# A change to a kernel

A Trainium2 kernel in raw Bass. Each change is traced through the code before it is run; then its result is given, and at the end why.

## The inputs

From the reference program:

~~~python
D_MODEL = 1024
BATCH = 1
SEQ = 1024
DEPTH = 1
HEAD_DIM = 64
SWA_Q_HEADS = 8
SWA_KV_HEADS = 2
SWA_GROUP = SWA_Q_HEADS // SWA_KV_HEADS
WINDOW = 128
SWA_BLOCK = 128
DIFF_HEADS = 4
DIFF_QBLOCK = 128
ROPE_THETA = 10000.0
N_EXPERTS = 32
TOP_K = 4
D_FF = D_MODEL
SWIGLU_LIMIT = 7.0
SWIGLU_ALPHA = 1.702
MOE_BLOCK = 128
RMS_EPS = 1e-5
SWA_Q_W = SWA_Q_HEADS * HEAD_DIM
SWA_KV_W = SWA_KV_HEADS * HEAD_DIM
DIFF_QK_W = DIFF_HEADS * 2 * HEAD_DIM
DIFF_V_W = DIFF_HEADS * 2 * HEAD_DIM
IN_SPLITS = (SWA_Q_W, SWA_KV_W, SWA_KV_W, DIFF_QK_W, DIFF_QK_W, DIFF_V_W, D_MODEL, D_MODEL)
IN_WIDTH = sum(IN_SPLITS)
kernel_name = "hybrid_swa_sink_diffattn_gated_moe"
_drawn_inputs = setup_inputs
def setup_inputs(seed: int = 0) -> dict:
    key = jax.random.key(seed)
    ks = jax.random.split(key, 22)
    n = lambda k, shape, s: jax.random.normal(k, shape, jnp.float32) * s
    L, D, E, F = DEPTH, D_MODEL, N_EXPERTS, D_FF
    return {
        "x": n(ks[0], (BATCH, SEQ, D), 1.0),
        "attn_norm_g": 1.0 + n(ks[1], (L, D), 0.01),
        "w_in": n(ks[2], (L, D, IN_WIDTH), D ** -0.5),
        "b_in": n(ks[3], (L, IN_WIDTH), 0.02),
        "swa_sinks": n(ks[4], (L, SWA_Q_HEADS), 0.5),
        "diff_lambda_q1": n(ks[5], (L, HEAD_DIM), 0.1),
        "diff_lambda_k1": n(ks[6], (L, HEAD_DIM), 0.1),
        "diff_lambda_q2": n(ks[7], (L, HEAD_DIM), 0.1),
        "diff_lambda_k2": n(ks[8], (L, HEAD_DIM), 0.1),
        "diff_subln_g": 1.0 + n(ks[9], (L, 2 * HEAD_DIM), 0.01),
        "w_swa_out": n(ks[10], (L, SWA_Q_W, D), SWA_Q_W ** -0.5),
        "w_diff_out": n(ks[11], (L, DIFF_V_W, D), DIFF_V_W ** -0.5),
        "w_o": n(ks[12], (L, D, D), D ** -0.5),
        "ffn_norm_g": 1.0 + n(ks[13], (L, D), 0.01),
        "router_w": n(ks[14], (L, D, E), D ** -0.5),
        "router_b": n(ks[15], (L, E), 0.01),
        "w1": n(ks[16], (L, E, D, 2 * F), D ** -0.5),
        "b1": n(ks[17], (L, E, 2 * F), 0.01),
        "w2": n(ks[18], (L, E, F, D), F ** -0.5),
        "b2": n(ks[19], (L, E, D), 0.01),
        "final_norm_g": 1.0 + n(ks[20], (D,), 0.01),
    }
def setup_inputs(seed=0):
    import zlib
    import numpy as np
    out = dict(_drawn_inputs(seed))
    spreads = {}
    factors = {'swa_sinks': 7.391,
     'diff_lambda_q1': 29.08,
     'diff_subln_g': 7.894,
     'b1': 8.0,
     'b2': 46.537,
     'final_norm_g': 200.0,
     'ffn_norm_g': 2.922,
     'router_b': 8.872}
    for name, (base, spread) in spreads.items():
        noise = np.random.default_rng([zlib.crc32(name.encode()), seed]).standard_normal(out[name].shape)
        drawn = base * np.exp(spread * noise) if base else spread * noise
        out[name] = __import__('jax').numpy.asarray(drawn.astype(out[name].dtype))
    for name, factor in factors.items():
        out[name] = (out[name] * factor).astype(out[name].dtype)
    return out
~~~

## The kernel

This version passes the check below. Parts that the changes do not touch are left out, as marked.

~~~python
import numpy as np
from contextlib import ExitStack
import concourse.bass as bass
from concourse import mybir
F32 = mybir.dt.float32
BF16 = mybir.dt.bfloat16
I32 = mybir.dt.int32
U32 = mybir.dt.uint32
ALU = mybir.AluOpType
ACT = mybir.ActivationFunctionType
AX = mybir.AxisListType
P = 128
D = 1024
S = 1024
NT = S // P
KD = D // P
# ... lines 17 to 19 left out
NEXP, TOPK = 32, 4
FF = 1024
EPS = 1e-5
ATT_SCALE = HD ** -0.5
# ... lines 24 to 35 left out
    before = np.where(k > q, 0.0, NEG).astype(np.float32)
# ... lines 37 to 45 left out
def keys_of(unit):
    kind, i, _ = unit
    if kind == "diff":
        return list(range(i + 1))
    return [i - 1, i] if i else [0]
def program(nc, a, debug=None):
    with ExitStack() as kept:
# ... lines 53 to 61 stand in the diff
    ctx = ExitStack()
    with ctx:
        def sb(name, shape, dt=F32):
            return ctx.enter_context(nc.sbuf_tensor(name, shape, dt))
        def sem(name):
            return ctx.enter_context(nc.semaphore(name))
        pair = [ctx.enter_context(nc.psum_tensor(f"pair{i}", [P, 1024], F32)) for i in range(2)]
        bank = [pair[i // 2][:, 512 * (i % 2):512 * (i % 2 + 1)] for i in range(4)]
        bank += [ctx.enter_context(nc.psum_tensor(f"bank{i}", [P, 512], F32))[:, :] for i in range(4, 8)]
        ident, causal, band = tabs_s[:, 0:P], tabs_s[:, 2 * P:3 * P], tabs_s[:, P:3 * P]
# ... lines 72 to 90 left out
        reg_p = reg_r[:, 0:8192]
        reg_w = reg_r[:, 8192:16384]
        reg_kv = reg_r[:, 16384:]
        reg_g = sb("reg_g", [P, 2048])
        hT = reg_h[:, :].rearrange("p (k n) -> p k n", k=KD)
        x2 = reg_h[:, :].rearrange("p (t n) -> p t n", t=NT)
# ... lines 97 to 119 left out
        early_in, late_in = sem("early_in"), sem("late_in")
        x_in = [sem("x_in0"), sem("x_in1")]
        rms_ready = sem("rms_ready")
        h_ready = sem("h_ready")
        h_turned = sem("h_turned")
        hT_act, hT_dve = sem("hT_act"), sem("hT_dve")
        w_in_s = [sem("w_in0"), sem("w_in1")]
        proj_done, proj_taken = sem("proj_done"), sem("proj_taken")
        rope_ready, rope_turned, qk_stored = sem("rope_ready"), sem("rope_turned"), sem("qk_stored")
        lam_dot, lam_exp = sem("lam_dot"), sem("lam_exp")
        score_ready, max_ready, exp_ready = sem("score_ready"), sem("max_ready"), sem("exp_ready")
        mix_ready, p_turned = sem("mix_ready"), sem("p_turned")
        pT_act, pT_dve = sem("pT_act"), sem("pT_dve")
        pv_ready, o_taken = sem("pv_ready"), sem("o_taken")
        subln_rms, subln_done = sem("subln_rms"), sem("subln_done")
        o_turned, oaT_ready, obT_ready = sem("o_turned"), sem("oaT_ready"), sem("obT_ready")
# ... lines 136 to 142 stand in the diff
        NPROJ = len(CHUNKS) * NT
        block = ctx.enter_context(nc.Block())
        @block.sync
        def _(sp):
            sp.dma_start(tabs_s[:, :], tabs_d).then_inc(early_in, 16)
            sp.dma_start(g1_b, a["attn_norm_g"][0].partition_broadcast(P)).then_inc(early_in, 16)
# ... lines 149 to 167 left out
            with nc.allow_non_contiguous_dma(reason="2048 gate biases, one for a partition"):
# ... lines 169 to 188 left out
            sp.dma_start(w_sd[:, 1, :, :], a["w_diff_out"][0].rearrange("(j p) n -> p j n", p=P)).then_inc(wsd_in, 16)
            for g in range(2, 4):
                load_gate(g)
            sp.dma_start(wo_s, a["w_o"][0].rearrange("(k p) n -> p k n", p=P)).then_inc(wo_in, 16)
            for g in range(4, 2 * KD):
# ... lines 194 to 200 stand in the diff
                act.wait_ge(x_in[t % 2], 16 * (t // 2 + 1))
                act.activation(junk, xin[t % 2], ACT.Square, accum_out=ss1[:, t:t + 1])
                act.drain()
                act.activation(rms1[:, t:t + 1], ss1[:, t:t + 1], ACT.Sqrt, bias=eps_c, scale=1.0 / D).then_inc(rms_ready, 1)
            def store_h(t):
                act.wait_ge(h_turned, 2 * t + 1)
                act.activation(hT[:, 0:4, t * P:(t + 1) * P], bank[4 + 2 * (t % 2)][:, :].rearrange("p (k n) -> p k n", k=4),
                               ACT.Copy).then_inc(hT_act, 1)
            act.wait_ge(lam_dot, 1)
            def store_qk(n):
# ... lines 211 to 214 left out
                if c == 1:
                    act.activation(kaT[:, blk], b[:, 0:P], ACT.Copy).then_inc(qk_stored, 1)
                else:
                    dst = {0: qaT, 2: qbT, 3: kbT}[c]
                    act.activation(dst[:, :, blk], b[:, :].rearrange("p (j n) -> p j n", j=4), ACT.Copy).then_inc(qk_stored, 1)
            for t in range(NT + 1):
                if t < NT:
                    norm_rms(t)
# ... lines 223 to 229 left out
            act.activation(lam_e, lam_s, ACT.Exp).then_inc(lam_exp, 1)
            def exps(u):
                kind, i, j = UNITS[u]
                n = len(keys_of(UNITS[u])) * P
                for c in range(2):
# ... lines 235 to 238 left out
                    act.activation(probs[u % 2][c][:, 0:n], pair[c][:, 0:n], ACT.Exp, bias=nm[:, s:s + 1],
                                   scale=ATT_SCALE, accum_out=lsum[:, s:s + 1]).then_inc(exp_ready, 1)
                    if kind == "swa":
                        head = j + 4 * c
                        act.activation(sink_e[:, s:s + 1], sinks[:, head:head + 1], ACT.Exp, bias=nm[:, s:s + 1]).then_inc(exp_ready, 1)
            def store_p(u):
# ... lines 245 to 250 left out
                act.activation(pT[u % 2][:, 0:w], bank[4][:, 0:w], ACT.Copy).then_inc(pT_act, 1)
# ... lines 252 to 258 left out
            act.activation(rmsb, ssb, ACT.Sqrt, bias=eps_c, scale=1.0 / (2 * HD)).then_inc(subln_rms, 1)
            for i in range(NT):
                act.wait_ge(o_turned, 2 * i + 1)
                act.activation(qaT[:, :, i * P:(i + 1) * P], bank[2 * (i % 2)][:, :].rearrange("p (j n) -> p j n", j=4),
                               ACT.Copy).then_inc(oaT_ready, 1)
            for s in range(4 * KD):
# ... lines 265 to 268 left out
                act.activation(sg[(s // 2) % 2][br], bank[br][:, :], ACT.Sigmoid,
                               bias=gate_bias[:, 8 * br + d:8 * br + d + 1]).then_inc(gate_sig, 1)
        @block.vector
        def _(dve):
            dve.memset(eps_c, EPS).then_inc(lam_dot, 1)
            def norm(t):
# ... lines 275 to 279 left out
                dve.scalar_tensor_tensor(out=hn[t % 2], in0=xin[t % 2], scalar=rstd1[:, t:t + 1], in1=g1_b,
                                         op0=ALU.mult, op1=ALU.mult).then_inc(h_ready, 1)
# ... lines 282 to 285 left out
            def bias_and_rope(n):
# ... lines 287 to 304 left out
                for h in range(2):
                    dve.tensor_tensor(rv[:, :, h, :], xv[:, :, 1 - h, :],
                                      sv[:, h, :].unsqueeze(1).to_broadcast([P, heads, HD // 2]), ALU.mult)
                dve.drain()
                dve.tensor_tensor(x[:, 0:w].rearrange("p (h e) -> p h e", h=heads), x[:, 0:w].rearrange("p (h e) -> p h e", h=heads),
                                  cos_s[:, t, :].unsqueeze(1).to_broadcast([P, heads, HD]), ALU.mult)
# ... lines 311 to 330 left out
            for n in range(2):
                dve.tensor_tensor_reduce(junk_o[:, n * HD:(n + 1) * HD], lamv[:, 2 * n * HD:(2 * n + 1) * HD],
                                         lamv[:, (2 * n + 1) * HD:(2 * n + 2) * HD], 1.0, 0.0, ALU.mult, ALU.add,
                                         lam_s[:, n:n + 1]).then_inc(lam_dot, 1)
            dve.tensor_scalar(neg_sinks, sinks, -1.0, None, ALU.mult)
            dve.tensor_scalar(subln[:, :], subln[:, :], 1.0 - LAM_INIT, None, ALU.mult)
# ... lines 337 to 340 left out
            def maxima(u):
                kind, i, j = UNITS[u]
                keys = keys_of(UNITS[u])
                for c in range(2):
# ... lines 345 to 353 left out
                    if kind == "swa":
                        head = j + 4 * c
                        dve.tensor_scalar(nm[:, s:s + 1], mx[:, s:s + 1], -ATT_SCALE, neg_sinks[:, head:head + 1],
                                          ALU.mult, ALU.min).then_inc(max_ready, 1)
                    elif n > masked:
                        dve.tensor_scalar(nm[:, s:s + 1], mx[:, s:s + 1], coef[:, c:c + 1], -ATT_SCALE, ALU.max, ALU.mult).then_inc(max_ready, 1)
                    else:
                        dve.tensor_scalar(nm[:, s:s + 1], mx[:, s:s + 1], -ATT_SCALE, None, ALU.mult).then_inc(max_ready, 1)
            def exp_count(u):
                return 2 * u + 2 * units_before("swa", u)
            def mix(u):
# ... lines 365 to 376 left out
                dve.scalar_tensor_tensor(out=coef[:, 0:1], in0=lsum[:, s:s + 1], scalar=neg_lam, in1=r[:, 1:2],
                                         op0=ALU.mult, op1=ALU.mult)
                dve.drain()
                pr = probs[u % 2]
                dve.scalar_tensor_tensor(out=pr[0][:, 0:n], in0=pr[1][:, 0:n], scalar=coef[:, 0:1], in1=pr[0][:, 0:n],
                                         op0=ALU.mult, op1=ALU.add).then_inc(mix_ready, 1)
# ... lines 383 to 391 left out
            def finish(u):
# ... lines 393 to 396 left out
                if kind == "swa":
                    for c in range(2):
                        ins = dve.tensor_scalar(oan[:, i, j, c * HD:(c + 1) * HD], o[:, c * HD:(c + 1) * HD], r[:, c:c + 1], None, ALU.mult)
                    ins.then_inc(o_taken, 1)
                else:
                    dve.tensor_scalar(obn[:, i, j, :], o[:, 0:P], r[:, 0:1], None, ALU.mult)
                    dve.drain()
                    dve.tensor_tensor_reduce(junk_o, obn[:, i, j, :], obn[:, i, j, :], 1.0, 0.0, ALU.mult, ALU.add,
# ... lines 405 to 417 left out
            for i in range(NT):
                o = obn[:, i, :, :]
                dve.tensor_tensor(o, o, rstdb[:, 4 * i:4 * i + 4].unsqueeze(2).to_broadcast([P, 4, P]), ALU.mult)
                dve.drain()
                dve.tensor_tensor(o, o, subln[:, :].unsqueeze(1).to_broadcast([P, 4, P]), ALU.mult).then_inc(subln_done, 1)
# ... lines 423 to 430 left out
            for m in range(2 * KD):
                d, half = m // 2, m % 2
                for br in range(2):
# ... lines 434 to 436 left out
                    ins = dve.tensor_tensor(g, g, bank[2 + br + 2 * (m % 2)], ALU.mult)
# ... lines 438 to 440 left out
        def _(pe):
# ... lines 442 to 499 left out
            def turn_p(u):
# ... lines 501 to 515 left out
                if ins is None:
                    pe.drain()
                    pe.sem_inc(p_turned, 1)
# ... lines 519 to 582 left out
                        pe.wait_ge(mix_done, m - 1)
                    oT = (qaT, qbT)[br]
                    for j in range(4):
                        ins = pe.matmul(bank[2 + br + 2 * (m % 2)], w_sd[:, br, j, d * P:(d + 1) * P], oT[:, j, tok],
                                        start=(j == 0), stop=(j == 3))
                    ins.then_inc(y_ready, 1)
# ... lines 589 to 595 stand in the diff
ROWS = S + CAP
PIECES = 4
PC = FF // PIECES
SWIGLU_LIMIT, SWIGLU_ALPHA = 7.0, 1.702
def expert_constants():
    p = np.arange(P)
    f = np.zeros((P, 640), np.float32)
    f[:, 0:CAP] = np.arange(CAP)[None, :]
    f[:, 384:387] = S + p[:, None] + P * np.arange(CT)[None, :]
    f[:CANDS, 387] = CAP * (1 + p[:CANDS] // NEXP)
# ... lines 606 to 609 left out
    b = np.zeros((P, 256 + 8 * 6 + 1), np.float32)
    b[:, 0:128] = (p[:, None] < p[None, :])
    b[:, 128:256] = 1.0
    g = b[:, 256:304].reshape(P, 8, 6)
    g[:, :, 0] = np.arange(8)[None, :]
    g[:, :, 1] = p[:, None]
# ... lines 616 to 622 stand in the diff
    ident = tabs_s[:, 0:P]
    xn_d = nc.dram_tensor("xn_rows", [ROWS, D], F32, kind="Internal").ap()
    acc_d = nc.dram_tensor("acc_rows", [ROWS, D], F32, kind="Internal").ap()
    with ExitStack() as ctx:
        def sb(name, shape, dt=F32):
            return ctx.enter_context(nc.sbuf_tensor(name, shape, dt))
        def sem(name):
            return ctx.enter_context(nc.semaphore(name))
        bank = [ctx.enter_context(nc.psum_tensor(f"xbank{i}", [P, 512], F32)) for i in range(8)]
        x2 = reg_h[:, :].rearrange("p (t n) -> p t n", t=NT)
        w1r = reg_r[:, 0:16384].rearrange("p (q k h c) -> p q k h c", q=PIECES, k=KD, h=2)
        w2r = reg_r[:, 16384:].rearrange("p (q k c) -> p q k c", q=PIECES, k=KD)
        mixT = reg_r[:, 8192:16384].rearrange("p (k n) -> p k n", k=KD)
        wo_s = reg_r[:, 16384:].rearrange("p (k n) -> p k n", k=KD)
        xg = sb("xg", [P, CT, D])
        xT = sb("xT", [P, KD, CAP])
        actT = sb("actT", [P, KD, CAP])
        yT = sb("yT", [P, KD, CAP])
        yrow = sb("yrow", [P, CT, D])
# ... lines 642 to 650 left out
        onehot = sb("onehot", [P, NT, CAP], BF16)
        at = 0
        gl = [reg_h[:, at + n * CAP:at + (n + 1) * CAP] for n in range(2)]
        ul = [reg_h[:, at + (2 + n) * CAP:at + (3 + n) * CAP] for n in range(2)]
        sg = [reg_h[:, at + (4 + n) * CAP:at + (5 + n) * CAP] for n in range(2)]
        xgf, xTf, actf, yTf, yrf = (v[:, :, :].rearrange("p a b -> p (a b)") for v in (xg, xT, actT, yT, yrow))
# ... lines 657 to 668 left out
        hot = yrf[:, 512:640].rearrange("p (k e) -> p k e", k=TOPK)
# ... lines 670 to 676 left out
        iota_s = fcs[:, 0:CAP]
# ... lines 678 to 682 left out
        gcur = bcs[:, 256:304].rearrange("p (t v) -> p t v", t=NT)
# ... lines 684 to 686 left out
        top = sm[:, 32:96].rearrange("p (t k) -> p t k", t=NT)
        topi = sm[:, 96:160].bitcast(U32).rearrange("p (t k) -> p t k", t=NT)
        topf = sm[:, 160:192].rearrange("p (t k) -> p t k", t=NT)
        ex = sm[:, 192:224].rearrange("p (t k) -> p t k", t=NT)
        ntop, exs, rexs = sm[:, 224:232], sm[:, 232:240], sm[:, 240:248]
# ... lines 692 to 697 left out
        idxs, gates_s = sm[:, 336:339].bitcast(I32), sm[:, 340:343]
        ss3, rms3, rstd3 = sm[:, 352:360], sm[:, 360:368], sm[:, 368:376]
        spare = sm[0:1, 384:400]
        route_in, xn_out, acc_out, zero_out = sem("route_in"), [sem("xn_out0"), sem("xn_out1")], sem("acc_out"), sem("zero_out")
        setup, order_in = sem("setup"), sem("order_in")
        rms2_ready, xn_ready, xn_turned, xnT_act, xnT_dve = (sem(n) for n in ("rms2_ready", "xn_ready", "xn_turned", "xnT_act", "xnT_dve"))
        logits_done, logits_taken, top_ready, ex_ready, mask_ready = (sem(n) for n in ("logits_done", "logits_taken", "top_ready", "ex_ready", "mask_ready"))
        count_done, flag_ready, pos_done, cand_ready, list_done, list_ready = (
            sem(n) for n in ("count_done", "flag_ready", "pos_done", "cand_ready", "list_done", "list_ready"))
        gt_done, gt_taken, b2_done, acc_ready = (sem(n) for n in ("gt_done", "gt_taken", "b2_done", "acc_ready"))
        b1_turned, b1_taken = sem("b1_turned"), sem("b1_taken")
        w1_in = [sem(f"w1_in{q}") for q in range(PIECES)]
        w2_in = [sem(f"w2_in{q}") for q in range(PIECES)]
        o_proj, x2_done = sem("o_proj"), sem("x2_done")
        hot_ready, slots_done, slots_ready = sem("hot_ready"), sem("slots_done"), sem("slots_ready")
        rows_in, waits_taken = sem("rows_in"), sem("waits_taken")
        x_turned, xT_act, xT_dve = sem("x_turned"), sem("xT_act"), sem("xT_dve")
        up_done, up_taken, gate_ready, sig_ready, act_ready = (sem(n) for n in ("up_done", "up_taken", "gate_min", "sig_ready", "act_ready"))
        down_done, down_taken = sem("down_done"), sem("down_taken")
        y_turned, yrow_act, yrow_dve, sslots_ready, rows_added = (
            sem(n) for n in ("y_turned", "yrow_act", "yrow_dve", "sslots_ready", "rows_added"))
        f_g = sem("f_g")
        f_in, f_rms, f_ready, f_out = [sem(f"f_in{t}") for t in range(NT)], sem("f_rms"), sem("f_ready"), sem("f_out")
        fin = [v[:, n * D:(n + 1) * D] for v in (xgf, xTf, actf) for n in range(3)][:NT]
        fin_g, fin_junk = yTf[:, 0:D], yrf[:, 0:D]
        def by_slots(eng, count, body):
# ... lines 724 to 732 left out
            choose(VARIANTS)
# ... lines 734 to 741 left out
        def item(eng, what, i):
            return eng.value_load(listi[0:1, what, bass.ds(i, 1)], min_val=0, max_val=(NEXP - 1, CAP)[what])
# ... lines 744 to 749 left out
        block = ctx.enter_context(nc.Block())
# ... lines 751 to 799 left out
        def _(pool):
# ... lines 801 to 805 left out
            def gather(i_next, n):
                def rows(tiles):
                    pool.wait_ge(slots_ready, i_next + 1)
                    if not (isinstance(i_next, int) and i_next == 0):
                        pool.wait_ge(x_turned, CT * 2 * i_next)
# ... lines 811 to 817 left out
            def scatter(i, n):
                def rows(tiles):
                    pool.wait_ge(sslots_ready, i + 1)
                    pool.wait_ge(yrow_act, CT * (i + 1) + 1)
                    pool.wait_ge(yrow_dve, CT * (i + 1) + 1)
                    take_waits(2 * i + 3)
                    for m in range(tiles):
                        pool.indirect_dma_start(out=acc_d, out_offset=bass.IndirectOffsetOnAxis(ap=idxs[:, m:m + 1].bitcast(U32), axis=0),
                                                in_=yrow[:, m, :], in_offset=None, compute_op=ALU.add).then_inc(rows_added, 16)
# ... lines 827 to 837 left out
            with pool.Fori(0, EXTRA) as i:
                with pool.If(i < n_items):
                    n_now, n_next = item(pool, 1, i), item(pool, 1, i + 2)
                    gather(i + 2, n_next)
                    scatter(i, n_now)
        @block.scalar
        def _(act):
            act.wait_ge(setup, 1)
            def norm_rms(t):
                act.wait_ge(x2_done, 2 * (t + 1))
                act.activation(junk, x2[:, t, :], ACT.Square, accum_out=ss2[:, t:t + 1])
                act.drain()
                act.activation(rms2[:, t:t + 1], ss2[:, t:t + 1], ACT.Sqrt, bias=eps_c, scale=1.0 / D).then_inc(rms2_ready, 1)
            def store_xn(t):
                act.wait_ge(xn_turned, 2 * t + 1)
# ... lines 853 to 866 stand in the diff
            act.activation(gT[:, 0:512], bank[4][0:NEXP, :], ACT.Copy)
            act.activation(gT[:, 512:1024], bank[5][0:NEXP, :], ACT.Copy).then_inc(gt_taken, 1)
            def turn_x(i_next, n):
# ... lines 870 to 878 stand in the diff
                    for f in range(KD):
                        act.wait_ge(gate_ready, i * KD + (f + 1))
                        act.activation(sg[f % 2][:, 0:nv], gl[f % 2][:, 0:nv], ACT.Sigmoid, scale=SWIGLU_ALPHA).then_inc(sig_ready, 1)
                by_slots(act, n, body)
            def store_y(i, n):
                def body(nv):
                    for d in range(KD):
                        act.wait_ge(down_done, i * KD + (d + 1))
                        act.activation(yT[:, d, 0:nv], bank[4 + d % 2][:, 0:nv], ACT.Copy).then_inc(down_taken, 1)
                by_slots(act, n, body)
            def weigh_y(i, n):
                def tiles(nt):
# ... lines 891 to 899 stand in the diff
            turn_x(0, item(act, 1, 0))
            with act.Fori(0, EXTRA) as i:
                with act.If(i < n_items):
                    n_now, n_next = item(act, 1, i), item(act, 1, i + 1)
                    sigmoids(i, n_now)
                    turn_x(i + 1, n_next)
                    store_y(i, n_now)
                    weigh_y(i, n_now)
            for t in range(NT):
                act.wait_ge(f_in[t], 16)
                act.activation(fin_junk, fin[t], ACT.Square, accum_out=ss3[:, t:t + 1])
                act.drain()
                act.activation(rms3[:, t:t + 1], ss3[:, t:t + 1], ACT.Sqrt, bias=eps_c, scale=1.0 / D).then_inc(f_rms, 1)
        @block.vector
        def _(dve):
            dve.memset(eps_c, EPS).then_inc(setup, 1)
            dve.memset(zero, 0.0).then_inc(setup, 1)
# ... lines 917 to 922 stand in the diff
                    dve.tensor_tensor(v, v, bank[2 + half][:, :], ALU.add).then_inc(x2_done, 1)
            def norm(t):
                dve.wait_ge(rms2_ready, t + 1)
                dve.reciprocal(rstd2[:, t:t + 1], rms2[:, t:t + 1])
                dve.drain()
# ... lines 928 to 930 left out
                dve.scalar_tensor_tensor(out=xn[t % 2], in0=x2[:, t, :], scalar=rstd2[:, t:t + 1], in1=g2_b,
                                         op0=ALU.mult, op1=ALU.mult).then_inc(xn_ready, 1)
            def store_xn(t):
                dve.wait_ge(xn_turned, 2 * t + 2)
                if t >= 2:
                    dve.wait_ge(logits_done, t - 1)
                dve.tensor_copy(xnT[t % 2][:, 4:8, :], bank[5 + 2 * (t % 2)][:, :].rearrange("p (k n) -> p k n", k=4)).then_inc(xnT_dve, 1)
            def best(t):
# ... lines 939 to 941 left out
                dve.max(top[:, t, :], lg[:, t, :])
                dve.drain()
                dve.max_index(topi[:, t, :], top[:, t, :], lg[:, t, :])
                dve.tensor_scalar(ntop[:, t:t + 1], top[:, t, 0:1], -1.0, None, ALU.mult)
                dve.drain()
                dve.tensor_copy(topf[:, t, :], topi[:, t, 0:TOPK]).then_inc(top_ready, 1)
            def gate(t):
                dve.wait_ge(ex_ready, t + 1)
                dve.reciprocal(rexs[:, t:t + 1], exs[:, t:t + 1])
                dve.drain()
                dve.tensor_scalar(ex[:, t, :], ex[:, t, :], rexs[:, t:t + 1], None, ALU.mult)
                for k in range(TOPK):
                    dve.tensor_scalar(hot[:, k, :], iota_e, topf[:, t, k:k + 1], None, ALU.is_equal)
                dve.drain()
                dve.tensor_tensor(maskf[:, t, :], hot[:, 0, :], hot[:, 1, :], ALU.add)
                dve.tensor_scalar(gates[:, t, :], hot[:, 0, :], ex[:, t, 0:1], None, ALU.mult)
                for k in range(1, TOPK):
                    dve.drain()
                    if k >= 2:
                        dve.tensor_tensor(maskf[:, t, :], maskf[:, t, :], hot[:, k, :], ALU.add)
                    dve.scalar_tensor_tensor(out=gates[:, t, :], in0=hot[:, k, :], scalar=ex[:, t, k:k + 1], in1=gates[:, t, :],
                                             op0=ALU.mult, op1=ALU.add)
# ... lines 964 to 980 stand in the diff
            dve.tensor_tensor(gres, gv, gparts[:, :, :, 0], ALU.subtract)
            dve.drain()
            dve.tensor_copy(gparts[:, :, :, 1], gres)
            dve.drain()
            dve.tensor_tensor(gres2, gres, gparts[:, :, :, 1], ALU.subtract)
# ... lines 986 to 991 left out
            dve.tensor_tensor(rv, rv, maskf, ALU.mult)
# ... lines 993 to 997 left out
            dve.tensor_scalar(lists[:, 1, 0:NEXP], bank[2][:, 256:256 + NEXP], float(CAP), None, ALU.min)
# ... lines 999 to 1001 left out
            dve.tensor_scalar(cand_v[0:CANDS, 0, :], ones_f[0:CANDS, :], cand_exp, None, ALU.mult)
            dve.tensor_scalar(cand_v[0:CANDS, 2, :], ones_f[0:CANDS, :], cand_first, None, ALU.mult)
            dve.tensor_scalar(cand_n, cand_n, cand_first, float(CAP), ALU.subtract, ALU.min)
            dve.drain()
            dve.tensor_scalar(cand_v[0:CANDS, 1, :], ones_f[0:CANDS, :], cand_n, None, ALU.mult).then_inc(flag_ready, 1)
# ... lines 1007 to 1010 left out
            dve.tensor_scalar(cand_hot[0:CANDS, :], iota_e[0:CANDS, 0:NLIST - NEXP], cand_pos, cand_flag, ALU.is_equal, ALU.mult).then_inc(cand_ready, 1)
# ... lines 1012 to 1015 left out
            def slots(i_next, cond=None):
                e = item(dve, 0, i_next)
                dve.tensor_copy(rk0, rankm[:, bass.ds(e, 1), :].rearrange("p o t -> p (o t)"))
                dve.tensor_copy(basec, lists[:, 2, bass.ds(i_next, 1)])
                dve.tensor_copy(gcur[:, :, 3:6], gparts[:, bass.ds(e, 1), :, :].rearrange("p o t v -> p (o t) v"))
                dve.drain()
                dve.tensor_scalar(rk, rk0, basec, None, ALU.subtract)
                dve.drain()
                for t in range(NT):
                    ins = dve.tensor_scalar(onehot[:, t, :], iota_s, rk[:, t:t + 1], None, ALU.is_equal)
# ... lines 1026 to 1032 stand in the diff
                dve.drain()
                dve.tensor_tensor(padf, padf, unused_row, ALU.mult)
                dve.tensor_tensor(idxf, idxf, v[:, :, 1], ALU.add)
                dve.tensor_tensor(gateg, gateg, v[:, :, 4], ALU.add)
                dve.drain()
                dve.tensor_tensor(gateg, gateg, v[:, :, 5], ALU.add)
                dve.tensor_tensor(idxf, idxf, padf, ALU.add)
                dve.drain()
                if not (isinstance(i_next, int) and i_next == 0):
                    dve.wait_ge(rows_in, 16 * CT * i_next)
                dve.tensor_copy(idxg, idxf).then_inc(slots_ready, 1)
            def turn_x(i_next, n):
# ... lines 1045 to 1053 stand in the diff
                    for f in range(KD):
                        b = 2 * (f % 2)
                        g, u, s = gl[f % 2][:, 0:nv], ul[f % 2][:, 0:nv], sg[f % 2][:, 0:nv]
                        dve.wait_ge(up_done, i * KD + (f + 1))
                        dve.tensor_scalar(g, bank[b][:, 0:nv], b1c[:, f:f + 1], SWIGLU_LIMIT, ALU.add, ALU.min).then_inc(gate_ready, 1)
                        dve.tensor_scalar(u, bank[b + 1][:, 0:nv], b1c[:, KD + f:KD + f + 1], SWIGLU_LIMIT, ALU.add, ALU.min).then_inc(up_taken, 1)
# ... lines 1060 to 1062 left out
                        dve.wait_ge(sig_ready, i * KD + (f + 1))
                        dve.tensor_tensor(u, u, g, ALU.mult)
                        dve.drain()
                        dve.tensor_tensor(actT[:, f, 0:nv], u, s, ALU.mult).then_inc(act_ready, 1)
                by_slots(dve, n, body)
            def weigh_y(i, n):
# ... lines 1069 to 1077 stand in the diff
                dve.tensor_copy(b1c, b1T[:, bass.ds(e, 1), :].rearrange("p o f -> p (o f)"))
                dve.drain()
            def pass_on():
                dve.tensor_copy(idxa, idxg)
                dve.tensor_copy(gatea, gateg)
                dve.drain()
            def keep_slots(i):
                dve.wait_ge(rows_added, 16 * CT * i + 16)
                dve.tensor_copy(idxs, idxa)
                dve.tensor_copy(gates_s, gatea).then_inc(sslots_ready, 1)
                dve.drain()
            n_items = items(dve)
            dve.sem_inc(yrow_dve, 1)
            slots(0)
# ... lines 1092 to 1097 left out
            turn_x(0, item(dve, 1, 0))
            dve.wait_ge(zero_out, 32 * CT)
            dve.memset(yT[:, :, :], 0.0)
            pass_on()
            slots(1)
            read_slots(1)
            dve.wait_ge(b1_taken, 1)
            bias(0)
            dve.wait_ge(acc_out, 16 * NT)
# ... lines 1107 to 1119 stand in the diff
                dve.wait_ge(f_rms, t + 1)
                dve.reciprocal(rstd3[:, t:t + 1], rms3[:, t:t + 1])
                dve.drain()
                dve.scalar_tensor_tensor(out=fin[t], in0=fin[t], scalar=rstd3[:, t:t + 1], in1=fin_g,
                                         op0=ALU.mult, op1=ALU.mult).then_inc(f_ready, 1)
        @block.tensor
        def _(pe):
# ... lines 1127 to 1180 left out
            w = NLIST - NEXP
            for v in range(3):
                ins = pe.matmul(bank[1][:, v * w:(v + 1) * w], cand_v[0:CANDS, v, :], cand_hot[0:CANDS, :], start=True, stop=True)
            ins.then_inc(list_done, 1)
            def slots(i_next):
# ... lines 1186 to 1192 stand in the diff
                pe.wait_ge(rows_in, (i_next + 1) * 16 * CT)
                def tiles(nt):
                    for m in range(nt):
                        if m == 1 and not isinstance(i_next, int):
                            pe.wait_ge(up_taken, i_next * KD - 1)
                        if m == 2:
                            pe.wait_ge(xT_act, i_next * CT + 1)
                            pe.wait_ge(xT_dve, i_next * CT + 1)
# ... lines 1201 to 1215 stand in the diff
                        if c == 0:
                            pe.wait_ge(w1_in[q], (i + 1) * 32)
                        b = 2 * (f % 2)
                        if f >= 2:
                            pe.wait_ge(up_taken, i * KD + (f - 1))
                        for h in range(2):
                            for k in range(KD):
                                ins = pe.matmul(bank[b + h][:, 0:nv], w1r[:, q, k, h, c:c + P], xT[:, k, 0:nv], start=(k == 0), stop=(k == KD - 1))
                        ins.then_inc(up_done, 1)
# ... lines 1225 to 1230 stand in the diff
                        if c == 0:
                            pe.wait_ge(w2_in[q], (i + 1) * 16)
                        if d >= 2:
                            pe.wait_ge(down_taken, i * KD + (d - 1))
                        for k in range(KD):
                            ins = pe.matmul(bank[4 + d % 2][:, 0:nv], w2r[:, q, k, c:c + P], actT[:, k, 0:nv], start=(k == 0), stop=(k == KD - 1))
                        ins.then_inc(down_done, 1)
                by_slots(pe, n, body)
            def turn_y(i, n):
                pe.wait_ge(down_taken, (i + 1) * KD)
                def tiles(nt):
                    for m in range(nt):
                        if m == 2:
                            pe.wait_ge(yrow_act, i * CT + 2)
                            pe.wait_ge(yrow_dve, i * CT + 2)
# ... lines 1246 to 1255 stand in the diff
            pe.wait_ge(gt_taken, 1)
            for n in range(2 * NT):
                t, half = n // 2, n % 2
                if n >= 2:
                    pe.wait_ge(acc_ready, n - 1)
                pe.matmul(bank[6 + n % 2][:, :], gT[:, t * P:(t + 1) * P], b2n[:, half * 512:(half + 1) * 512],
                          start=True, stop=True).then_inc(b2_done, 1)
# ... lines 1263 to 1269 stand in the diff
            pe.reg_load(reg_next, listi[0:1, 1, 1:2])
# ... lines 1271 to 1284 stand in the diff
_INS = ["x", "attn_norm_g", "w_in", "b_in", "swa_sinks", "diff_lambda_q1", "diff_lambda_k1", "diff_lambda_q2", "diff_lambda_k2",
        "diff_subln_g", "w_swa_out", "w_diff_out", "w_o", "ffn_norm_g", "router_w", "router_b", "w1", "b1", "w2", "b2", "final_norm_g"]
def kernel(**inputs):
    import concourse.bacc as bacc
    from concourse.bass_utils import run_bass_kernel_spmd
# ... lines 1290 to 1299 left out
~~~

## The check

Each version is built for the chip and then run in the instruction-level simulator with its race detector on. The run must end, and the outputs must be finite and agree with the reference within bounds. A version can fail by a data race, a semaphore race, a deadlock, NaN or inf, wrong values, a read of memory that it has not written, or a refusal by the build. The simulator fills memory that was never written with NaN and refuses most reads of bytes that still belong to an earlier tile.

## Change 1, to the kernel above

~~~diff
--- before.py
+++ after.py
@@ -53,9 +53,10 @@
         tabs_s = kept.enter_context(nc.sbuf_tensor("tabs_s", [P, 3 * P], F32))
         reg_h = kept.enter_context(nc.sbuf_tensor("reg_h", [P, 8192], F32))
         reg_r = kept.enter_context(nc.sbuf_tensor("reg_r", [P, 3 * 8192], F32))
-        attention_half(nc, a, tabs_s, reg_h, reg_r)
-        expert_half(nc, a, tabs_s, reg_h, reg_r)
-def attention_half(nc, a, tabs_s, reg_h, reg_r):
+        x_back = kept.enter_context(nc.semaphore("x_back"))
+        attention_half(nc, a, tabs_s, reg_h, reg_r, x_back)
+        expert_half(nc, a, tabs_s, reg_h, reg_r, x_back)
+def attention_half(nc, a, tabs_s, reg_h, reg_r, x_back):
     tabs, rope = shape_constants()
     tabs_d = nc.inline_tensor(tabs, name="masks_table").ap()
     rope_d = nc.inline_tensor(rope, name="rope_table").ap()
@@ -136,7 +137,6 @@
         wsd_in, wo_in = sem("wsd_in"), sem("wo_in")
         gw_in = [sem(f"gw_in{i}") for i in range(4)]
         gate_ready, gate_sig, y_ready, mix_done = sem("gate_ready"), sem("gate_sig"), sem("y_ready"), sem("mix_done")
-        x_back = sem("x_back")
         x_d = a["x"][0].rearrange("(t p) n -> t p n", p=P)
         w_in_d = a["w_in"][0].rearrange("(k p) n -> p k n", p=P)
         N_EARLY, N_LATE = 4 * 16, 10 * 16
@@ -194,7 +194,6 @@
                 load_gate(g)
             sp.wait_ge(gate_ready, 4 * KD)
             sp.dma_start(x2, a["x"][0].rearrange("(t p) n -> p t n", p=P)).then_inc(x_back, 16)
-            sp.wait_ge(x_back, 16)
         @block.scalar
         def _(act):
             def norm_rms(t):
@@ -589,7 +588,7 @@
             pe.wait_ge(wo_in, 16)
 CAP = 384
 CT = CAP // P
-VARIANTS = list(range(96, CAP + 1, 32))
+VARIANTS = [96] + list(range(128, CAP + 1, 16))
 EXTRA = NEXP + (S * TOPK) // (CAP + 1)
 NLIST = 48
 CANDS = 2 * NEXP
@@ -616,7 +615,7 @@
     g[:, :, 2] = 1.0
     b[:, 304] = 1.0
     return f, b
-def expert_half(nc, a, tabs_s, reg_h, reg_r):
+def expert_half(nc, a, tabs_s, reg_h, reg_r, x_back):
     fc, bc = expert_constants()
     fc_d = nc.inline_tensor(fc, name="slot_table").ap()
     bc_d = nc.inline_tensor(bc, name="order_table").ap()
@@ -853,14 +852,15 @@
                 if t >= 2:
                     act.wait_ge(logits_done, t - 1)
                 act.activation(xnT[t % 2][:, 0:4, :], bank[4 + 2 * (t % 2)][:, :].rearrange("p (k n) -> p k n", k=4), ACT.Copy).then_inc(xnT_act, 1)
-            for t in range(NT):
-                norm_rms(t)
-                if t >= 1:
+            for t in range(NT + 4):
+                if t < NT:
+                    norm_rms(t)
+                if 1 <= t <= NT:
                     store_xn(t - 1)
-            store_xn(NT - 1)
-            for t in range(NT):
-                act.wait_ge(top_ready, t + 1)
-                act.activation(ex[:, t, :], top[:, t, 0:TOPK], ACT.Exp, bias=ntop[:, t:t + 1], accum_out=exs[:, t:t + 1]).then_inc(ex_ready, 1)
+                if t >= 4:
+                    act.wait_ge(top_ready, t - 3)
+                    act.activation(ex[:, t - 4, :], top[:, t - 4, 0:TOPK], ACT.Exp, bias=ntop[:, t - 4:t - 3],
+                                   accum_out=exs[:, t - 4:t - 3]).then_inc(ex_ready, 1)
             act.wait_ge(b1_turned, 1)
             act.activation(b1T[:, :, :].rearrange("p e f -> p f e"), bank[3][:, :].rearrange("p (f e) -> p f e", f=2 * KD), ACT.Copy).then_inc(b1_taken, 1)
             act.wait_ge(gt_done, 1)
@@ -870,9 +870,7 @@
                 def tiles(nt):
                     for m in range(nt):
                         act.wait_ge(x_turned, i_next * 2 * CT + (2 * m + 1))
-                        act.activation(xT[:, 0:4, m * P:(m + 1) * P], bank[(6, 0, 6)[m]][:, :].rearrange("p (k n) -> p k n", k=4), ACT.Copy).then_inc(xT_act, 1)
-                    if nt < CT:
-                        act.sem_inc(xT_act, CT - nt)
+                        act.activation(xT[:, 0:4, m * P:(m + 1) * P], bank[(6, 0, 6)[m]][:, :].rearrange("p (k n) -> p k n", k=4), ACT.Copy).then_inc(xT_act, 1 + (CT - nt) * (m == nt - 1))
                 by_tiles(act, n, tiles)
             def sigmoids(i, n):
                 def body(nv):
@@ -891,9 +889,7 @@
                     act.wait_ge(sslots_ready, i + 1)
                     for m in range(nt):
                         act.wait_ge(y_turned, i * 2 * CT + (2 * m + 1))
-                        act.activation(yrow[:, m, 0:512], bank[(6, 4, 6)[m]][:, :], ACT.Copy, scale=gates_s[:, m:m + 1]).then_inc(yrow_act, 1)
-                    if nt < CT:
-                        act.sem_inc(yrow_act, CT - nt)
+                        act.activation(yrow[:, m, 0:512], bank[(6, 4, 6)[m]][:, :], ACT.Copy, scale=gates_s[:, m:m + 1]).then_inc(yrow_act, 1 + (CT - nt) * (m == nt - 1))
                 by_tiles(act, n, tiles)
             n_items = items(act)
             act.sem_inc(yrow_act, 1)
@@ -917,6 +913,8 @@
             dve.wait_ge(route_in, 6 * 16)
             dve.wait_ge(order_in, 16)
             def residual(t):
+                if t == 0:
+                    dve.wait_ge(x_back, 16)
                 for half in range(2):
                     v = x2[:, t, half * 512:(half + 1) * 512]
                     dve.wait_ge(o_proj, 2 * t + half + 1)
@@ -964,17 +962,17 @@
                 dve.drain()
                 dve.tensor_copy(maskb[:, t, 0:NEXP], maskf[:, t, :])
                 dve.tensor_copy(maskb[:, t, NEXP:CANDS], maskf[:, t, :]).then_inc(mask_ready, 1)
-            for t in range(NT + 3):
-                if t < NT:
-                    residual(t)
+            for t in range(NT + 4):
                 if 1 <= t <= NT:
                     norm(t - 1)
                 if 2 <= t <= NT + 1:
                     store_xn(t - 2)
-                if t >= 3:
+                if 3 <= t <= NT + 2:
                     best(t - 3)
-            for t in range(NT):
-                gate(t)
+                if t >= 4:
+                    gate(t - 4)
+                if t < NT:
+                    residual(t)
             gv = gates.rearrange("p t e -> p e t")
             dve.tensor_copy(gparts[:, :, :, 0], gv)
             dve.drain()
@@ -1026,7 +1024,7 @@
                 ins.then_inc(hot_ready, 1)
             def read_slots(i_next):
                 dve.wait_ge(slots_done, i_next + 1)
-                v = bank[0][:, 0:CT * 6].rearrange("p (m v) -> p m v", m=CT)
+                v = bank[5][:, 0:CT * 6].rearrange("p (m v) -> p m v", m=CT)
                 dve.tensor_scalar(padf, v[:, :, 2], -1.0, 1.0, ALU.mult, ALU.add)
                 dve.tensor_scalar(idxf, v[:, :, 0], float(P), None, ALU.mult)
                 dve.tensor_copy(gateg, v[:, :, 3])
@@ -1045,9 +1043,7 @@
                 def tiles(nt):
                     for m in range(nt):
                         dve.wait_ge(x_turned, i_next * 2 * CT + (2 * m + 2))
-                        dve.tensor_copy(xT[:, 4:8, m * P:(m + 1) * P], bank[(7, 1, 7)[m]][:, :].rearrange("p (k n) -> p k n", k=4)).then_inc(xT_dve, 1)
-                    if nt < CT:
-                        dve.sem_inc(xT_dve, CT - nt)
+                        dve.tensor_copy(xT[:, 4:8, m * P:(m + 1) * P], bank[(7, 1, 7)[m]][:, :].rearrange("p (k n) -> p k n", k=4)).then_inc(xT_dve, 1 + (CT - nt) * (m == nt - 1))
                 by_tiles(dve, n, tiles)
             def swiglu(i, n):
                 def body(nv):
@@ -1069,9 +1065,7 @@
                 def tiles(nt):
                     for m in range(nt):
                         dve.wait_ge(y_turned, i * 2 * CT + (2 * m + 2))
-                        dve.tensor_scalar(yrow[:, m, 512:1024], bank[(7, 5, 7)[m]][:, :], gates_s[:, m:m + 1], None, ALU.mult).then_inc(yrow_dve, 1)
-                    if nt < CT:
-                        dve.sem_inc(yrow_dve, CT - nt)
+                        dve.tensor_scalar(yrow[:, m, 512:1024], bank[(7, 5, 7)[m]][:, :], gates_s[:, m:m + 1], None, ALU.mult).then_inc(yrow_dve, 1 + (CT - nt) * (m == nt - 1))
                 by_tiles(dve, n, tiles)
             def bias(j):
                 e = item(dve, 0, j)
@@ -1107,13 +1101,13 @@
             with dve.Fori(0, EXTRA) as i:
                 with dve.If(i < n_items):
                     n_now, n_next = item(dve, 1, i), item(dve, 1, i + 1)
+                    slots(i + 2)
                     swiglu(i, n_now)
-                    turn_x(i + 1, n_next)
-                    slots(i + 2)
-                    bias(i + 1)
                     keep_slots(i)
                     pass_on()
                     read_slots(i + 2)
+                    turn_x(i + 1, n_next)
+                    bias(i + 1)
                     weigh_y(i, n_now)
             dve.wait_ge(f_g, 16)
             for t in range(NT):
@@ -1186,7 +1180,7 @@
                 pe.wait_ge(hot_ready, i_next + 1)
                 for m in range(CT):
                     for t in range(NT):
-                        ins = pe.matmul(bank[0][:, m * 6:(m + 1) * 6], onehot[:, t, m * P:(m + 1) * P], gcur[:, t, :],
+                        ins = pe.matmul(bank[5][:, m * 6:(m + 1) * 6], onehot[:, t, m * P:(m + 1) * P], gcur[:, t, :],
                                         start=(t == 0), stop=(t == NT - 1))
                 ins.then_inc(slots_done, 1)
             def turn_x(i_next, n):
@@ -1201,15 +1195,11 @@
                         for k in range(KD):
                             ins = pe.transpose(bank[(6, 0, 6)[m] + k // 4][:, (k % 4) * P:(k % 4 + 1) * P], xg[:, m, k * P:(k + 1) * P], ident)
                             if k % 4 == 3:
-                                ins.then_inc(x_turned, 1)
-                    if nt < CT:
-                        pe.drain()
-                        pe.sem_inc(x_turned, 2 * (CT - nt))
+                                ins.then_inc(x_turned, 1 + 2 * (CT - nt) * (m == nt - 1 and k == KD - 1))
                 by_tiles(pe, n, tiles)
             def up(i, n):
                 pe.wait_ge(xT_act, (i + 1) * CT)
                 pe.wait_ge(xT_dve, (i + 1) * CT)
-                pe.wait_ge(slots_ready, i + 2)
                 def body(nv):
                     for f in range(KD):
                         q, c = divmod(f * P, PC)
@@ -1225,6 +1215,7 @@
                 by_slots(pe, n, body)
             def down(i, n):
                 def body(nv):
+                    pe.wait_ge(slots_ready, i + 3)
                     pe.wait_ge(act_ready, (i + 1) * KD)
                     for d in range(KD):
                         q, c = divmod(d * P, PC)
@@ -1246,10 +1237,7 @@
                         for k in range(KD):
                             ins = pe.transpose(bank[(6, 4, 6)[m] + k // 4][:, (k % 4) * P:(k % 4 + 1) * P], yT[:, k, m * P:(m + 1) * P], ident)
                             if k % 4 == 3:
-                                ins.then_inc(y_turned, 1)
-                    if nt < CT:
-                        pe.drain()
-                        pe.sem_inc(y_turned, 2 * (CT - nt))
+                                ins.then_inc(y_turned, 1 + 2 * (CT - nt) * (m == nt - 1 and k == KD - 1))
                 by_tiles(pe, n, tiles)
             n_items = items(pe)
             slots(0)
@@ -1263,7 +1251,6 @@
             pe.wait_ge(acc_ready, 2 * NT)
             pe.wait_ge(slots_ready, 1)
             turn_x(0, item(pe, 1, 0))
-            pe.wait_ge(xT_act, CT)
             slots(1)
             reg_now, reg_next, reg_after = (pe.alloc_register(n) for n in ("tokens_now", "tokens_next", "tokens_after"))
             pe.reg_load(reg_now, listi[0:1, 1, 0:1])
@@ -1271,14 +1258,13 @@
             with pe.Fori(0, EXTRA) as i:
                 with pe.If(i < n_items):
                     n_now, n_next = pe.snap(reg_now), pe.snap(reg_next)
+                    up(i, n_now)
                     pe.reg_load(reg_after, listi[0:1, 1, bass.ds(i + 2, 1)])
-                    up(i, n_now)
                     pe.wait_ge(yrow_act, i * CT + 1)
                     pe.wait_ge(yrow_dve, i * CT + 1)
+                    slots(i + 2)
                     turn_x(i + 1, n_next)
                     down(i, n_now)
-                    pe.wait_ge(xT_act, (i + 2) * CT)
-                    slots(i + 2)
                     turn_y(i, n_now)
                     pe.reg_mov(reg_now, reg_next)
                     pe.reg_mov(reg_next, reg_after)
~~~

### Trace

1. Hunks in order, without judgement.
 - `x_back` moves to a kept semaphore, and SP's final wait on it goes. `residual(0)` now waits for it instead.
 - `VARIANTS` becomes 96, then 128 to 384 by 16.
 - ACT: norms, `store_xn` and the `ex` activations are merged in one loop of `NT + 4` trips. This touches `x2_done`, `xn_turned`, `top_ready`, `rms2_ready` and `ex_ready`.
 - ACT and DVE: trailing `sem_inc` calls are folded into the last activation or copy (`xT_act`, `yrow_act`, `xT_dve`, `yrow_dve`).
 - DVE: the routing loop runs `NT + 4` trips with `gate(t - 4)` inside it and `residual(t)` last.
 - `read_slots` and PE `slots` move from bank 0 to bank 5.
 - DVE's expert loop is reordered, with `slots(i + 2)` first.
 - PE: `x_turned` and `y_turned` increments are folded. `up` loses its `slots_ready` wait, `down` gains `slots_ready, i + 3`, and `slots(i + 2)` moves before `turn_x`. Two `xT_act` waits go, and `reg_load` moves.

2. `x_back`. The DMA writes `x2` in `reg_h`, a kept buffer. The first printed expert access to `x2` is `residual(0)`, now behind `dve.wait_ge(x_back, 16)`. ACT reads `x2` behind `x2_done`. The semaphore lives in `kept`, so it outlasts both halves. One increment of 16 meets one wait of 16.

3. `VARIANTS`. A count of 130 takes width 144, which needs two tiles. Each tile fills 128 columns of `xT`, so columns 0 to 143 are written. `choose` is left out. Nothing printed depends on a step of 32.

4. Folded increments. With nt=1, CT=3: `x_turned` gets 1 at k=3 and 1+4=5 at k=7, total 6 = 2*CT. With nt=3 the extra is 0, total 6. `xT_act` with nt=2 gets 1, then 2, total 3. The last waiter for m=0 wants 1 or 2, and both values are reached. The increment sits on the producing instruction, and by the Trainium skill's PSUM page engine-attached updates fire on completion, so dropping the drain loses nothing.

5. The merged routing loops. Is the interleaving of ACT and DVE satisfiable? First the DVE order, for each t:
 - `norm(t - 1)`, which waits `rms2_ready, t`
 - `store_xn(t - 2)`
 - `best(t - 3)`
 - `gate(t - 4)`, which begins `dve.wait_ge(ex_ready, t + 1)` in its own index
 - `residual(t)`, which increments `x2_done` twice

 The ACT order for each t is `norm_rms(t)` with `act.wait_ge(x2_done, 2 * (t + 1))`, then `store_xn(t - 1)`, then from t=4 `act.wait_ge(top_ready, t - 3)` and the `Exp` that increments `ex_ready`.

6. First trips by hand.
 - t=0: DVE does `residual(0)`, `x2_done` = 2. ACT `norm_rms(0)` passes on 2, `rms2_ready` = 1.
 - t=1: DVE `norm(0)` passes, then `residual(1)` gives 4. ACT `norm_rms(1)` passes on 4.
 - t=2: DVE `norm(1)`, `store_xn(0)`, `residual(2)` give 6.
 - t=3: DVE `norm(2)`, `store_xn(1)`, `best(0)` with `top_ready` = 1, then `residual(3)` gives `x2_done` = 8. ACT `norm_rms(3)` passes on 8, `rms2_ready` = 4, then `store_xn(2)`.
 The PE transposes and logits in between are left out. They can only delay these trips.

7. Trip t=4.
 - DVE: `norm(3)` wants `rms2_ready` 4, met. `store_xn(2)` and `best(1)` follow. `gate(0)` waits `ex_ready >= 1`.
 - ACT: `norm_rms(4)` waits `x2_done >= 10`, while the value is 8.
 - `ex_ready` is first incremented by ACT in this same trip, after `norm_rms(4)`.
 - `x2_done` reaches 9 and 10 only in `residual(4)`, which DVE runs after `gate(0)`.
 Does another increment exist? The printed increment of `x2_done` is the one in `residual`, and that of `ex_ready` is the one `Exp`. ACT's whole routing sequence is printed, with no earlier `Exp`. The waits are in program order on each queue, so neither engine can step past its own. The cycle `gate(0)` → `Exp(0)` → `norm_rms(4)` → `residual(4)` → `gate(0)` closes.

8. Was the old order free of it? Before, `residual(t)` led every DVE trip and all gates followed the loop, while ACT ran every `Exp` after every norm. With `residual` still first, `norm_rms(4)` would have had its 10 before `gate(0)`. Putting `residual` last together with `gate` inside is what closes the ring.

9. Bank 5 in the prologue. PE `slots(0)` stands before `pe.wait_ge(gt_taken, 1)`, while ACT reads `bank[5][0:NEXP, :]` into `gT`. It waits only `hot_ready >= 1` from DVE. No printed DVE wait before `slots(0)` depends on ACT's `gT` copy; DVE's `b1_taken` wait comes later and is not that copy. This may be an unordered PE write against an ACT read, though some lines of DVE's order part are left out. It lies after the routing loop, so it is never reached.

10. Bank 5 in the loop. `slots(i + 2)` follows `yrow_dve >= i * CT + 1`, which covers `weigh_y(i - 1)`'s read of bank 5. `hot_ready >= i + 3` comes after `read_slots(i + 1)` on DVE. `down(i)` waits `slots_ready >= i + 3`, given after `read_slots(i + 2)`. For i=0 those are 1, 3 and 3, all supplied. `keep_slots(i)` waits on the scatter of i-1, whose rows were finished one trip earlier.

11. Weighing. The cycle at t=4 depends on no timing or data: DVE holds at `ex_ready >= 1`, ACT at `x2_done >= 10`. The possible bank 5 race with `gT` comes later in the program and ranks second. The forecast is a run that stops in the expert half's routing loop without ending.

Verdict before the run: it deadlocks (chance of passing: 2 in 100).

### Result

The version deadlocked.

~~~text
DeadlockException: Deadlock detected!
simulate(): machine quiescent with 43 timeline(s) still parked — deadlock:
  core 0 I-10086: parked on SemWait { wait: SyncWait { sync_type: semaphore, id: 181, ant_name: Some("x2_done"), wait_mode: sem_ge_imm, wait_value: Some(9), wait_reg: None }, receive_overhead_ns: 29 }
  core 0 I-5114: parked on SemWait { wait: SyncWait { sync_type: semaphore, id: 151, ant_name: Some("xn_ready"), wait_mode: sem_ge_imm, wait_value: Some(5), wait_reg: None }, receive_overhead_ns: 0 }
  core 0 I-5297: parked on SemWait { wait: SyncWait { sync_type: semaphore, id: 165, ant_name: Some("list_ready"), wait_mode: sem_ge_imm, wait_value: Some(1), wait_reg: None }, receive_overhead_ns: 8 }
[cut]
~~~

## Trying a fix

Step 7 found it: the printed `x2_done` wait for 9, likely PE's, awaits `residual(4)`, behind `gate(0)`; ACT's 10 is cut. `Exp` must precede `norm_rms(4)`; this keeps DVE's new order. Step 9's bank 5 needs an earlier wait; bank 7 in `turn_y` needs `xT_dve`.

~~~diff
--- before.py
+++ after.py
@@ -854,12 +854,12 @@
                 act.activation(xnT[t % 2][:, 0:4, :], bank[4 + 2 * (t % 2)][:, :].rearrange("p (k n) -> p k n", k=4), ACT.Copy).then_inc(xnT_act, 1)
             for t in range(NT + 4):
+                if t >= 4:
+                    act.wait_ge(top_ready, t - 3)
+                    act.activation(ex[:, t - 4, :], top[:, t - 4, 0:TOPK], ACT.Exp, bias=ntop[:, t - 4:t - 3],
+                                   accum_out=exs[:, t - 4:t - 3]).then_inc(ex_ready, 1)
                 if t < NT:
                     norm_rms(t)
                 if 1 <= t <= NT:
                     store_xn(t - 1)
-                if t >= 4:
-                    act.wait_ge(top_ready, t - 3)
-                    act.activation(ex[:, t - 4, :], top[:, t - 4, 0:TOPK], ACT.Exp, bias=ntop[:, t - 4:t - 3],
-                                   accum_out=exs[:, t - 4:t - 3]).then_inc(ex_ready, 1)
             act.wait_ge(b1_turned, 1)
             act.activation(b1T[:, :, :].rearrange("p e f -> p f e"), bank[3][:, :].rearrange("p (f e) -> p f e", f=2 * KD), ACT.Copy).then_inc(b1_taken, 1)
@@ -1230,4 +1230,5 @@
             def turn_y(i, n):
                 pe.wait_ge(down_taken, (i + 1) * KD)
+                pe.wait_ge(xT_dve, (i + 2) * CT)
                 def tiles(nt):
                     for m in range(nt):
@@ -1241,6 +1242,6 @@
                 by_tiles(pe, n, tiles)
             n_items = items(pe)
+            pe.wait_ge(gt_taken, 1)
             slots(0)
-            pe.wait_ge(gt_taken, 1)
             for n in range(2 * NT):
                 t, half = n // 2, n % 2
~~~

`Exp(0)` needs only `best(0)` from DVE's trip 3, so `gate(0)` and `residual(4)` can proceed. `gt_taken` now guards bank 5. In the loop, `down_taken` comes from ACT alone; the new `xT_dve` wait orders DVE's bank 7 copies before `turn_y`, and DVE reaches them without it. The main risk is a left-out buffer that `gate` now shares with the norms. A pass is likelier than not. Chance of passing: 77 in 100.

The patched version passed the check.

The run confirms that the patched version ends, without a reported race and with values in bounds; it was not run on a chip. The patch cures the fault. "`Exp` must precede `norm_rms(4)`" is too strong: `residual(t)` before `gate(t - 4)` also opens the cycle. That PE awaited 9 is a guess at left-out lines. `slots(0)` no longer overlaps the `gT` copy. The bank 5 and bank 7 waits were not tested alone.

## Why change 1 failed

The rule comes from the code: each engine takes its waits in program order, so two queues stop when each awaited increment stands behind the other's wait. Before the change every `Exp` followed all the norms and every `gate` followed the DVE loop, so no `residual` stood behind a `gate`. A chip would hang too, since the Trainium skill's debugging page names unsatisfiable semaphore waits as a cause of hangs.

The trace in hindsight. The forecast was right, and by the right cause. Step 7 decided it; step 6 counted up to it and step 8 placed the cause in the new order.

Step 9 named a second possible fault: PE's `slots(0)` writes `bank[5]` while ACT may still read it into `gT`. It rested partly on left-out lines, and the failing run never got there. The patched version has `pe.wait_ge(gt_taken, 1)` before `slots(0)`.

The trace also missed a possible race on bank 7, which the failing run did not reach. There PE's `turn_y(i)` writes bank 7 after ACT's `down_taken`, and `down(i)` waits for `slots_ready`, which DVE gives before its own `turn_x(i + 1)`. Nothing printed then orders DVE's read of bank 7 before that write. Before the change, DVE's `slots(i + 2)` came after its `turn_x(i + 1)`, so PE's wait for `hot_ready` gave that order. Step 10 follows only bank 5. The patched version adds the `xT_dve` wait in `turn_y`; ACT's read of bank 6 is already ordered by `down_taken`, since ACT runs `turn_x(i + 1)` before `store_y(i)`.

No run had either of these two races alone, so the results do not prove them.

To carry over. When a software-pipelined loop of any engine is reordered, write out each trip's waits and increments for every queue that trades counts with it. Check, above all at the first trip of a new stage, that the blocked waits form no ring in which each needs an increment placed behind the next one's wait.
